# Attention stage: reordering the value matmuls on the tensor engine and the output-residual step on the vector engine within each group step

A Trainium2 kernel in raw Bass, reviewed for correctness before it was run.

## The reference

~~~python
import math
import jax, jax.numpy as jnp
from jax import lax
import numpy as np
D_MODEL = 1024
BATCH = 1
SEQ = 256
DEPTH = 2
DEC_BATCH = 1
DEC_SEQ = 1024
PAST_LEN = 256
GRID_W = 64
N_HEADS = 16
HEAD_DIM = D_MODEL // N_HEADS
WIN_H = 8
WIN_W = 16
Q_BW = WIN_W
KEY_BW = 2 * WIN_W
CTX_QBLOCK = 128
D_FF = ((8 * D_MODEL // 3 + 255) // 256) * 256
N_BANDS = 16
PE_DIM = 1 + 2 * N_BANDS
FILT_W = 64
MOD_SHIFT = 0.05
DECAY_MIN = math.log(1e2) / 1.5
DECAY_MAX = math.log(1e2) / 0.3
N_HY = (DEPTH + 1) // 2
N_NA = DEPTH // 2
ALPHA = (2 * DEPTH) ** 0.25
BETA = (8 * DEPTH) ** -0.25
LN_EPS = 1e-5
kernel_name = "hyena_natten_deepnorm_dit_step"
def layer_norm(x, g, b):
    xf = x.astype(jnp.float32)
    mu = jnp.mean(xf, axis=-1, keepdims=True)
    var = jnp.mean(jnp.square(xf - mu), axis=-1, keepdims=True)
    return ((xf - mu) * lax.rsqrt(var + LN_EPS) * g + b).astype(x.dtype)
def ada_params(cvec, w, b):
    m = (jax.nn.silu(cvec) @ w + b)[:, None, :]
    return jnp.split(m, 6, axis=-1)
def centred_conv3(z, w, b):
    zp = jnp.pad(z, ((0, 0), (1, 1), (0, 0)))
    return zp[:, :-2] * w[0] + zp[:, 1:-1] * w[1] + zp[:, 2:] * w[2] + b
def hyena_filters(L, pe_w1, pe_b1, pe_w2, pe_b2, pe_w3, sin_freq, decay):
    t = jnp.linspace(0.0, 1.0, L, dtype=jnp.float32)[:, None]
    w = (2.0 * math.pi / L) * jnp.arange(L, dtype=jnp.float32)[:, None]
    bands = jnp.linspace(1e-4, N_BANDS - 1, N_BANDS, dtype=jnp.float32)[None, :]
    feats = jnp.concatenate([t, jnp.cos(bands * w), jnp.sin(bands * w)], axis=-1)
    hdn = jnp.sin(sin_freq[0] * (feats @ pe_w1 + pe_b1))
    hdn = jnp.sin(sin_freq[1] * (hdn @ pe_w2 + pe_b2))
    k = (hdn @ pe_w3).astype(jnp.float32) * (jnp.exp(-t * jnp.abs(decay)) + MOD_SHIFT)
    return k[:, :D_MODEL], k[:, D_MODEL:]
def bidir_long_conv(v, k_fwd, k_bwd, bias):
    L = v.shape[1]
    k_circ = jnp.concatenate([k_fwd, jnp.zeros((1, D_MODEL), jnp.float32), k_bwd[:0:-1]], axis=0)
    kf = jnp.fft.rfft(k_circ, axis=0)
    vf = jnp.fft.rfft(v.astype(jnp.float32), n=2 * L, axis=1)
    y = jnp.fft.irfft(vf * kf[None], n=2 * L, axis=1)[:, :L]
    return (y + v.astype(jnp.float32) * bias).astype(v.dtype)
def hyena_mixer(u, w_in, sconv_w, sconv_b, k_fwd, k_bwd, bias, w_out):
    z = centred_conv3(u @ w_in, sconv_w, sconv_b)
    x0, x1, v = jnp.split(z, 3, axis=-1)
    y = bidir_long_conv(v * x1, k_fwd, k_bwd, bias) * x0
    return y @ w_out
def split_heads(qkv):
    B, L, _ = qkv.shape
    qkv = qkv.reshape(B, L, 3, N_HEADS, HEAD_DIM).transpose(2, 0, 3, 1, 4)
    return qkv[0], qkv[1], qkv[2]
def merge_heads(o):
    B, H, L, d = o.shape
    return o.transpose(0, 2, 1, 3).reshape(B, L, H * d)
def na_context(h, w_qkv, w_out):
    B, S, _ = h.shape
    q, k, v = split_heads(h @ w_qkv)
    nb = S // CTX_QBLOCK
    qb = jnp.moveaxis(q.reshape(B, N_HEADS, nb, CTX_QBLOCK, HEAD_DIM), 2, 0) * HEAD_DIM ** -0.5
    def attend(qblk):
        s = jnp.einsum('bhqd,bhkd->bhqk', qblk, k).astype(jnp.float32)
        p = jax.nn.softmax(s, axis=-1).astype(v.dtype)
        return jnp.einsum('bhqk,bhkd->bhqd', p, v)
    o = jnp.moveaxis(lax.map(attend, qb), 0, 2).reshape(B, N_HEADS, S, HEAD_DIM)
    return merge_heads(o) @ w_out, k, v
def na_latent(h, k_ctx, v_ctx, w_qkv, rpb, w_out):
    B, L, _ = h.shape
    rows = L // GRID_W
    kh = min(WIN_H, rows)
    nj = GRID_W // Q_BW
    nk = kh * KEY_BW
    q, k, v = split_heads(h @ w_qkv)
    r = np.arange(rows)
    row0 = np.clip(r - kh // 2, 0, rows - kh)
    key_rows = row0[:, None] + np.arange(kh)[None, :]
    j = np.arange(nj)
    band0 = np.clip(j * Q_BW - WIN_W // 2, 0, GRID_W - KEY_BW)
    key_cols = band0[:, None] + np.arange(KEY_BW)[None, :]
    idx = (key_rows[:, None, :, None] * GRID_W + key_cols[None, :, None, :]).reshape(rows, nj, nk)
    kg = k[:, :, idx]
    vg = v[:, :, idx]
    qb = q.reshape(B, N_HEADS, rows, nj, Q_BW, HEAD_DIM) * HEAD_DIM ** -0.5
    q_cols = j[:, None] * Q_BW + np.arange(Q_BW)[None, :]
    win0 = np.clip(q_cols - WIN_W // 2, 0, GRID_W - WIN_W)
    kc = key_cols[:, None, :]
    col_ok = (kc >= win0[..., None]) & (kc < win0[..., None] + WIN_W)
    valid = np.broadcast_to(col_ok[:, :, None, :], (nj, Q_BW, kh, KEY_BW)).reshape(nj, Q_BW, nk)
    dr_i = (key_rows - r[:, None] + WIN_H - 1)[:, None, None, :, None]
    dc_i = np.clip(kc - q_cols[:, :, None] + WIN_W - 1, 0, 2 * WIN_W - 2)[None, :, :, None, :]
    bias = rpb[:, dr_i, dc_i].reshape(N_HEADS, rows, nj, Q_BW, nk).astype(jnp.float32)
    s_loc = jnp.einsum('bhrjqd,bhrjkd->bhrjqk', qb, kg).astype(jnp.float32) + bias[None]
    s_loc = jnp.where(valid, s_loc, -jnp.inf)
    s_ctx = jnp.einsum('bhrjqd,bhkd->bhrjqk', qb, k_ctx).astype(jnp.float32)
    p = jax.nn.softmax(jnp.concatenate([s_loc, s_ctx], axis=-1), axis=-1).astype(v.dtype)
    o = (jnp.einsum('bhrjqk,bhrjkd->bhrjqd', p[..., :nk], vg)
         + jnp.einsum('bhrjqk,bhkd->bhrjqd', p[..., nk:], v_ctx))
    o = o.reshape(B, N_HEADS, L, HEAD_DIM)
    return merge_heads(o) @ w_out
def swiglu(h, w_in, w_out):
    g, u = jnp.split(h @ w_in, 2, axis=-1)
    return (jax.nn.silu(g) * u) @ w_out
def setup_inputs(seed: int = 0) -> dict:
    key = jax.random.key(seed)
    ks = iter(jax.random.split(key, 40))
    f32 = jnp.float32
    def nrm(shape, scale):
        return jax.random.normal(next(ks), shape, f32) * scale
    D = D_MODEL
    return {
        "x_prompt": nrm((BATCH, SEQ, D), 1.0),
        "x_sample": nrm((DEC_BATCH, DEC_SEQ, D), 1.0),
        "cache_k": nrm((DEC_BATCH, N_NA, N_HEADS, PAST_LEN, HEAD_DIM), 1.0),
        "cache_v": nrm((DEC_BATCH, N_NA, N_HEADS, PAST_LEN, HEAD_DIM), 1.0),
        "c": nrm((DEC_BATCH, D), 1.0),
        "c_ctx": nrm((D,), 1.0),
        "ada_w": nrm((DEPTH, D, 6 * D), 0.5 * D ** -0.5),
        "ada_b": nrm((DEPTH, 6 * D), 0.02),
        "ln1_g": 1.0 + nrm((DEPTH, D), 0.02),
        "ln1_b": nrm((DEPTH, D), 0.02),
        "ln2_g": 1.0 + nrm((DEPTH, D), 0.02),
        "ln2_b": nrm((DEPTH, D), 0.02),
        "ffn_w_in": nrm((DEPTH, D, 2 * D_FF), D ** -0.5),
        "ffn_w_out": nrm((DEPTH, D_FF, D), BETA * D_FF ** -0.5),
        "hy_w_in": nrm((N_HY, D, 3 * D), D ** -0.5),
        "hy_sconv_w": nrm((N_HY, 3, 3 * D), 3 ** -0.5),
        "hy_sconv_b": nrm((N_HY, 3 * D), 0.02),
        "hy_pe_w1": nrm((N_HY, PE_DIM, FILT_W), PE_DIM ** -0.5),
        "hy_pe_b1": nrm((N_HY, FILT_W), 0.02),
        "hy_pe_w2": nrm((N_HY, FILT_W, FILT_W), FILT_W ** -0.5),
        "hy_pe_b2": nrm((N_HY, FILT_W), 0.02),
        "hy_pe_w3": nrm((N_HY, FILT_W, 2 * D), FILT_W ** -0.5),
        "hy_sin_freq": 1.0 + nrm((N_HY, 2, FILT_W), 0.1),
        "hy_decay": jax.random.uniform(next(ks), (N_HY, 2 * D), f32, DECAY_MIN, DECAY_MAX),
        "hy_bias": nrm((N_HY, D), 1.0),
        "hy_w_out": nrm((N_HY, D, D), BETA * D ** -0.5),
        "na_w_qkv": nrm((N_NA, D, 3 * D), D ** -0.5),
        "na_rpb": nrm((N_NA, N_HEADS, 2 * WIN_H - 1, 2 * WIN_W - 1), 0.1),
        "na_w_out": nrm((N_NA, D, D), BETA * D ** -0.5),
    }
def reference(x_prompt, x_sample, cache_k, cache_v, c, c_ctx, ada_w, ada_b, ln1_g, ln1_b, ln2_g, ln2_b,
              ffn_w_in, ffn_w_out, hy_w_in, hy_sconv_w, hy_sconv_b, hy_pe_w1, hy_pe_b1, hy_pe_w2, hy_pe_b2,
              hy_pe_w3, hy_sin_freq, hy_decay, hy_bias, hy_w_out, na_w_qkv, na_rpb, na_w_out):
    xp, xs = x_prompt, x_sample
    new_k, new_v = [], []
    for i in range(DEPTH):
        sh1_p, sc1_p, g1_p, sh2_p, sc2_p, g2_p = ada_params(c_ctx[None, :], ada_w[i], ada_b[i])
        sh1_s, sc1_s, g1_s, sh2_s, sc2_s, g2_s = ada_params(c, ada_w[i], ada_b[i])
        hp = xp * (1.0 + sc1_p) + sh1_p
        hs = xs * (1.0 + sc1_s) + sh1_s
        j = i // 2
        if i % 2 == 0:
            filt = (hy_pe_w1[j], hy_pe_b1[j], hy_pe_w2[j], hy_pe_b2[j], hy_pe_w3[j], hy_sin_freq[j], hy_decay[j])
            kf_p, kb_p = hyena_filters(xp.shape[1], *filt)
            kf_s, kb_s = hyena_filters(xs.shape[1], *filt)
            op = hyena_mixer(hp, hy_w_in[j], hy_sconv_w[j], hy_sconv_b[j], kf_p, kb_p, hy_bias[j], hy_w_out[j])
            os_ = hyena_mixer(hs, hy_w_in[j], hy_sconv_w[j], hy_sconv_b[j], kf_s, kb_s, hy_bias[j], hy_w_out[j])
        else:
            op, k_ctx, v_ctx = na_context(hp, na_w_qkv[j], na_w_out[j])
            new_k.append(k_ctx)
            new_v.append(v_ctx)
            os_ = na_latent(hs, cache_k[:, j], cache_v[:, j], na_w_qkv[j], na_rpb[j], na_w_out[j])
        xp = layer_norm(ALPHA * xp + g1_p * op, ln1_g[i], ln1_b[i])
        xs = layer_norm(ALPHA * xs + g1_s * os_, ln1_g[i], ln1_b[i])
        fp = swiglu(xp * (1.0 + sc2_p) + sh2_p, ffn_w_in[i], ffn_w_out[i])
        fs = swiglu(xs * (1.0 + sc2_s) + sh2_s, ffn_w_in[i], ffn_w_out[i])
        xp = layer_norm(ALPHA * xp + g2_p * fp, ln2_g[i], ln2_b[i])
        xs = layer_norm(ALPHA * xs + g2_s * fs, ln2_g[i], ln2_b[i])
    new_k_arr = jnp.stack(new_k, axis=1)
    new_v_arr = jnp.stack(new_v, axis=1)
    return (xp, xs, new_k_arr, new_v_arr)
_drawn_inputs = setup_inputs
def setup_inputs(seed=0):
    import zlib
    import numpy as np
    out = dict(_drawn_inputs(seed))
    spreads = {}
    factors = {'cache_k': 8.0, 'cache_v': 7.547, 'na_rpb': 64.0}
    for name, (base, spread) in spreads.items():
        noise = np.random.default_rng([zlib.crc32(name.encode()), seed]).standard_normal(out[name].shape)
        drawn = base * np.exp(spread * noise) if base else spread * noise
        out[name] = __import__('jax').numpy.asarray(drawn.astype(out[name].dtype))
    for name, factor in factors.items():
        out[name] = (out[name] * factor).astype(out[name].dtype)
    return out
~~~

## The kernel before

This version passed the check below.

Parts that the change does not touch are left out, as marked.

~~~python
import concourse.bass as bass
from concourse import mybir
from contextlib import ExitStack
import math
import numpy as np
F32 = mybir.dt.float32
F32R = mybir.dt.float32r
BF16 = mybir.dt.bfloat16
ALU = mybir.AluOpType
ACT = mybir.ActivationFunctionType
AX = mybir.AxisListType
D = 1024
KT = D // 128
LS, LP = 1024, 256
TOK = LS + LP
CHUNKS = ((0, 512), (512, 1024), (1024, TOK))
PARTS = ((0, LS), (LS, TOK))
DFF = 2816
FC = DFF // 256
NH, HD = 16, 64
GW = 64
ALPHA = (2 * 2) ** 0.25
EPS = 1e-5
FILT, PE_DIM = 64, 33
TWO_PI_HI = 6.28125
TWO_PI_LO = 2 * math.pi - TWO_PI_HI
MAGIC = 12582912.0
MASKED = -1e30
RPB_H, RPB_W = 23, 63
BANDS = (0, 8, 24, 32)
BIAS_X = (16, 8, 8, 0)
BIAS_T = (0, 1, 1, 2)
SH1, SC1, G1, SH2, SC2, G2 = range(6)
E_FILT, E_IN, E_FWD, E_INV, E_OUT, E_FFN, E_QKV = 20, 24, 9, 24, 8, 6 * FC, 24
def hyena_natten_step(nc, t):
    ctx = ExitStack()
    with ctx:
        names = [0]
        def sb(name, shape, dt=F32, where=ctx):
            names[0] += 1
            return where.enter_context(nc.sbuf_tensor(f"{name}_{names[0]}", shape, dt))
        def sem(name, where=ctx):
            names[0] += 1
            if where is ctx:
                return ctx.enter_context(nc.semaphore(f"{name}_{names[0]}"))
            handle = nc.alloc_semaphore(f"{name}_{names[0]}")
# ... lines 47 to 74 left out
        def dram(name, shape):
            return nc.dram_tensor(name, shape, F32).ap()
# ... lines 77 to 104 left out
        def products(pe, c, blocks, chunks, start=True, stop=True):
            for b, (blk, xh, xl, out) in enumerate(blocks):
                for term, (w, x) in enumerate(((wh, xh), (wh, xl), (wl, xh))):
                    for c0, c1 in chunks:
                        last = pe.matmul(out[:, c0:c1], w[:, c % 2, blk * 128:blk * 128 + 128], x[:, c0:c1],
                                         start=start and b == 0 and term == 0,
                                         stop=stop and b == len(blocks) - 1 and term == 2)
            return last
        def wsrc(w):
# ... lines 114 to 120 left out
        with stage() as st:
# ... lines 122 to 129 left out
            ps_mlp = st.enter_context(nc.psum_tensor("ps_mlp", [128, 1536], F32))
# ... lines 131 to 194 left out
        with stage() as st:
# ... lines 196 to 205 left out
            ps = [st.enter_context(nc.psum_tensor(f"ps_f{b}", [128, 512], F32)) for b in range(8)]
# ... lines 207 to 346 left out
        with stage() as st:
# ... lines 348 to 357 left out
            def _(dve):
                modulation(dve, coef, 0, SC1, SH1, None)
                for k in range(KT + 1):
                    if k < KT:
# ... lines 362 to 367 left out
                        ins.then_inc(xm_ok, 1)
                    if k % 2 == 0 and k:
                        dve.wait_ge(xm_ok, k)
                        dve.wait_ge(xh_ok, k)
# ... lines 372 to 392 left out
        with stage() as st:
# ... lines 394 to 396 left out
            pg = [st.enter_context(nc.psum_tensor(f"ps_in{g}", [128, 1536], F32)) for g in range(2)]
            pt = st.enter_context(nc.psum_tensor("ps_tr", [128, 512], F32))
            pa = st.enter_context(nc.psum_tensor("ps_ad", [128, 512], F32))
# ... lines 400 to 404 left out
            TR = ((0, 4, pt), (4, 8, pt), (8, 10, pa))
# ... lines 406 to 510 left out
            def _(pe):
# ... lines 512 to 528 left out
                with pe.Fori(0, 4) as i:
                    for cc in range(2):
                        for role in range(3):
# ... lines 532 to 537 left out
                            for k in range(KT):
                                if role == 2 and k == 7:
                                    pe.wait_ge(fold, i * 2 + (cc + 1))
                                    pe.wait_ge(tl_ok, 1 + i * 6 + (3 * cc - 1))
# ... lines 542 to 553 left out
        with stage() as st:
# ... lines 555 to 557 left out
            pf = [st.enter_context(nc.psum_tensor(f"ps_fw{g}", [128, 2048], F32)) for g in range(2)]
# ... lines 559 to 648 left out
        with stage() as st:
# ... lines 650 to 654 left out
            pi = [st.enter_context(nc.psum_tensor(f"ps_iv{g}", [128, 1536], F32)) for g in range(2)]
# ... lines 656 to 689 left out
            def _(pool):
                split_lo(pool, e0)
                split_lo(pool, e0 + 1)
                def step(c, i):
                    for j in range(3):
                        n = 3 * c + j + 2
                        split_lo(pool, e0 + n, i, 6, 512 if n < E_INV and n % 3 == 2 else 1024)
                rounds(step, pool)
            @block.scalar
            def _(act):
# ... lines 700 to 707 left out
                def step(c, i):
                    for j in range(3):
                        n = 3 * c + j + 2
                        split_hi(act, e0 + n, i, 6, 512 if n < E_INV and n % 3 == 2 else 1024)
                        act.wait_ge(w_used, at(e0 + 3 * c + j + 1, i, 6))
                        if j == 1:
# ... lines 714 to 769 left out
        def stage_out(layer, e0, xt, s1, s2):
            with stage() as st:
                sq = sb("sq", [128, 2, TOK], F32, st)
                pg = [st.enter_context(nc.psum_tensor(f"ps_out{layer}{g}", [128, 1536], F32)) for g in range(2)]
# ... lines 774 to 831 left out
        def stage_norm(layer, ln, xt, s1, s2, then):
            with stage() as st:
# ... lines 834 to 837 left out
                pm = st.enter_context(nc.psum_tensor(f"ps_mean{layer}{ln}", [128, 1536], F32))
                pv = st.enter_context(nc.psum_tensor(f"ps_sq{layer}{ln}", [128, 1536], F32))
# ... lines 840 to 844 left out
                if groups:
                    awr = sb("ada_raw2", [128, 2, 4, 512], F32, st)
                    row = sb("ada_row", [2, 512], F32, st)
                    pa = st.enter_context(nc.psum_tensor(f"ps_ar{ln}", [128, 512], F32))
                    pt = st.enter_context(nc.psum_tensor(f"ps_at{ln}", [128, 512], F32))
# ... lines 850 to 866 left out
                def _(pe):
# ... lines 868 to 877 left out
                    for g in range(groups):
                        if g:
                            pe.wait_ge(row_ok, g)
                        for half in range(2):
                            pe.wait_ge(a_in[half], 16 * g + 16)
                            for k in range(4):
                                last = pe.matmul(pa[0:2, :], silc[:, 4 * half + k, :], awr[:, half, k, :],
                                                 start=half == 0 and k == 0, stop=half == 1 and k == 3)
                            last.then_inc(pe_a, 1)
                        if g:
# ... lines 888 to 919 left out
                def _(dve):
# ... lines 921 to 934 left out
                    for k in range(KT + 1):
                        if k < KT:
# ... lines 937 to 940 left out
                            dve.tensor_tensor(xn[:, k % 2, :], xn[:, k % 2, :], rstd[:, :], ALU.mult).then_inc(xn_ok, 1)
                        if k >= 1 and then != "end":
                            if k >= 3:
                                dve.wait_ge(xl_ok, k - 2)
# ... lines 945 to 964 left out
        def stage_ffn(layer, e0, xt, s1, s2, last_stage):
            with stage() as st:
# ... lines 967 to 970 left out
                pg = [st.enter_context(nc.psum_tensor(f"ps_ff{layer}{g}", [128, 1536], F32)) for g in range(2)]
# ... lines 972 to 982 left out
                def _(sp):
                    def load(n, e, r):
                        for j in range(n):
                            if last_stage and r is None and e + 2 + j >= e0 + E_FFN:
                                continue
                            load_entry(sp, e + 2 + j, wsrc(at(e + 2 + j - wsh, r, 12)), r, 12)
                    rounds(lambda i, e, r: load(4, e, r), lambda i, e, r: load(2, e, r), sp)
                @block.scalar
                def _(act):
                    def step_in(i, e, r):
                        for k in range(2):
                            act.wait_ge(w_used, at(e + 2 * k + 1, r, 12))
                            if not (r is None and k == 0):
                                act.wait_ge(gated, at(2 * i + k, r, 4))
                            act.activation(sg[:, :], pg[0][:, 0:TOK], ACT.Silu).then_inc(silu, 1)
# ... lines 998 to 1001 left out
                    def step_out(i, e, r):
# ... lines 1003 to 1005 left out
                        else:
                            for m in range(8):
# ... lines 1008 to 1010 left out
                                act.activation((sg, hf)[m % 2][:, :], xt[:, m, :], ACT.Square).then_inc(sq_ok, 1)
                                if m % 4 == 3 and not last_stage:
                                    split_hi(act, e + 2 + m // 4)
                    rounds(step_in, step_out, act)
                @block.gpsimd
                def _(pool):
# ... lines 1017 to 1024 left out
                    def step_out(i, e, r):
# ... lines 1026 to 1028 left out
                        else:
                            for m in range(8):
                                pool.wait_ge(out_ok, 8 + 8 * i + m + 1)
                                pool.wait_ge(s1_ok, m + 1)
                                pool.tensor_tensor(s1[:, :], s1[:, :], xt[:, m, :], ALU.add).then_inc(s1_ok, 1)
                                if m % 4 == 3 and not last_stage:
                                    split_lo(pool, e + 2 + m // 4)
                    rounds(step_in, step_out, pool)
                @block.vector
                def _(dve):
                    dve.sem_inc(out_ok, 8)
                    dve.memset(s2[:, :], 0.0).then_inc(s2_ok, 1)
                    def step_in(i, e, r):
                        for k in range(2):
                            dve.wait_ge(w_used, at(e + 2 * k + 2, r, 12))
                            dve.wait_ge(silu, at(2 * i + k + 1, r, 4))
                            if not (r is None and k == 0):
                                dve.wait_ge(hl_ok, at(2 * i + k, r, 4))
                            dve.tensor_tensor(hf[:, :], sg[:, :], pg[1][:, 0:TOK], ALU.mult).then_inc(gated, 1)
                    def step_out(i, e, r):
                        for m in range(8):
# ... lines 1050 to 1059 left out
                            ins.then_inc(out_ok, 1)
                            if r is None and m >= 1:
                                dve.wait_ge(sq_ok, m)
                                dve.wait_ge(s2_ok, m)
# ... lines 1064 to 1071 left out
                def _(pe):
                    def step_in(i, e, r):
                        for j in range(4):
                            pe.wait_ge(w_split, at(e + j + 1, r, 12))
                            if j < 2 and r is not None:
                                pe.wait_ge((silu, gated)[j], at(2 * i, r, 4))
                                pe.wait_ge(out_ok, at(8 * (i - 1) + 7 + j, r, 16))
# ... lines 1079 to 1082 left out
                    def step_out(i, e, r):
                        pe.wait_ge(hl_ok, at(2 * i + 2, r, 4))
                        for m in range(8):
                            if m % 4 == 0:
                                pe.wait_ge(w_split, at(e + m // 4 + 1, r, 12))
                            if m < 2 and r is not None:
                                pe.wait_ge((silu, gated)[m], at(2 * i + 4, r, 4))
                            elif m < 2:
# ... lines 1091 to 1097 left out
        def stage_qkv(e0):
            with stage() as st:
# ... lines 1100 to 1106 left out
                pg = [st.enter_context(nc.psum_tensor(f"ps_qkv{g}", [128, 1536], F32)) for g in range(2)]
                pv = [st.enter_context(nc.psum_tensor(f"ps_v{g}", [128, 512], F32)) for g in range(2)]
# ... lines 1109 to 1113 left out
                EV = e0 + 16
# ... lines 1115 to 1192 left out
                def _(act):
# ... lines 1194 to 1230 left out
                    for n in range(20):
# ... lines 1232 to 1235 left out
                        if n == 0:
                            act.wait_ge(z_out[0], 1 + 32 * 4 + 48 * 4)
                            act.wait_ge(z_out[1], 1 + 32 * 4 + 48 * 4)
                        elif m >= 2 and h == 0:
                            act.wait_ge(v_out[m % 2], 16 * (m // 2))
                        act.activation(zv[m % 2][:, 4 * h:4 * h + 4, 0, :],
# ... lines 1242 to 1272 left out
                def _(pe):
# ... lines 1274 to 1283 left out
                    for n in range(20):
# ... lines 1285 to 1289 left out
                        for k in range(KT):
# ... lines 1291 to 1293 left out
                            for term, (x, w) in enumerate(((xh, vwh), (xh, vwl), (xl, vwh))):
                                last = pe.matmul(pv[h][:, :], x, w[:, k, 512 * h:512 * h + 512],
                                                 start=k == 0 and term == 0, stop=k == KT - 1 and term == 2)
                        last.then_inc(v_mm, 1)
        def layer_rest(layer, e0):
# ... lines 1299 to 1310 left out
        with stage() as st:
            U, G = 20, 10
# ... lines 1313 to 1323 left out
            ps_s = [st.enter_context(nc.psum_tensor(f"ps_s{b}", [128, 1024], F32)) for b in range(2)]
            ps_l = [st.enter_context(nc.psum_tensor(f"ps_l{b}", [128, 512], F32)) for b in range(2)]
            ps_c = st.enter_context(nc.psum_tensor("ps_c", [128, 512], F32))
            ps_o = st.enter_context(nc.psum_tensor("ps_o", [128, 512], F32))
# ... lines 1328 to 1375 left out
            def scored(g, last):
                return not (last and g >= G - 1)
            @block.sync
            def _(sp):
                def load_qk(pair, hh):
                    rows = slice(64 * hh, 64 * hh + 64)
                    for hl in range(2):
                        for half in range(2):
                            sp.dma_start(qq[64 * half:64 * half + 64, hh, hl, :].bitcast(F32),
                                         q_d[hl, pair, rows, :]).then_inc(kq_in[hh], 16)
                    for hl in range(2):
# ... lines 1387 to 1409 left out
                        sp.wait_ge(mk_ok, 1)
                    sp.dma_start(pb[:, :, :].rearrange("p a b -> p (a b)")[:, 0:1152],
                                 flat[:, 1152 * n:1152 * n + 1152]).then_inc(m_in, 16)
                    if n == 0:
                        load_bias(0, 0)
                for n in (0, 4, 1, 2, 3, 5):
                    load_v(0, n)
                load_qk(0, 1)
                load_bias(0, 1)
                with sp.Fori(1, 8) as i:
                    sp.wait_ge(s_mm, unit_at(i, 10 - U))
                    load_qk(i, 0)
                    sp.wait_ge(bm_ok, local_at(i, 8 - 16))
                    load_bias(i, 0)
                    for n in range(3):
                        sp.wait_ge(pv_mm, group_at(i, PV0 + 6 + n - G))
                        load_v(i, n)
                    sp.wait_ge(s_mm, unit_at(i, 20 - U))
                    load_qk(i, 1)
                    sp.wait_ge(bm_ok, local_at(i, 16 - 16))
                    sp.wait_ge(pv_mm, group_at(i, PV0 + 9 - G))
                    load_v(i, 4)
                    load_v(i, 3)
                    load_bias(i, 1)
                    sp.wait_ge(pv_mm, group_at(i, PV0 + 10 - G))
                    load_v(i, 5)
            @block.tensor
            def _(pe):
                def scores(i, u):
                    hh, j, half = unit(u)
                    if u % 10 == 0:
                        pe.wait_ge(kq_in[hh], i * 96 + (96 * (u // U) + 96))
                    if u >= 2:
                        pe.wait_ge(sm_ok, unit_at(i, u - 1))
                    out = ps_s[u % 2]
                    c0 = LS + 128 * half if j is None else 256 * j + 128 * half
                    if j is None:
                        parts = ((out[:, 0:256], kk[:, hh, LS:TOK]),)
                    else:
                        k = kk[:, hh, 0:LS]
                        parts = ((out[:, 0:256], kk[:, hh, TOK:1536]),
                                 (out[:, 256:512].rearrange("p (r c) -> p r c", c=32), grid(k, 4 * half, 8, BANDS[j], 32)),
                                 (out[:, 512:640].rearrange("p (r c) -> p r c", c=32), grid(k, 4 * half + 8, 4, BANDS[j], 32)))
                    for dst, keys in parts:
                        for hl in range(2):
                            last = pe.matmul(dst, qq[:, hh, hl, c0:c0 + 128], keys, start=hl == 0, stop=hl == 1)
                    last.then_inc(s_mm, 1)
                def turn(dst, u, b):
                    return pe.transpose(dst, pb[:, u % U % 3, 128 * b:128 * b + 128], ident[:, :])
                def turn_local(i, u):
                    pe.wait_ge(pn_ok, unit_at(i, u + 1))
                    if u >= 2:
                        pe.wait_ge(ll_ok, local_at(i, locals_before(u - 1)))
                    for b in range(3):
                        last = turn(ps_l[u % 2][:, 128 * b:128 * b + 128], u, 2 + b)
                    last.then_inc(tl_mm, 1)
                def turn_ctx(i, g):
                    if g:
                        pe.wait_ge(lc_ok, group_at(i, g))
                    for half in range(2):
                        pe.wait_ge(pn_ok, unit_at(i, 2 * g + half + 1))
                        for b in range(2):
                            last = turn(ps_c[:, 256 * b + 128 * half:256 * b + 128 * half + 128], 2 * g + half, b)
                        last.then_inc(tc_mm, 1)
                def mix(i, g):
                    hh, j, _ = unit(2 * g)
                    if g == 0:
                        pe.wait_ge(v_in[4], i * 16 + 16)
                    if hh == 0:
                        if j is None:
                            pe.wait_ge(v_in[5], i * 16 + 16)
                        else:
                            pe.wait_ge(v_in[j], i * 64 + 64)
                    if j is not None:
                        pe.wait_ge(ll_ok, local_at(i, locals_before(2 * g + 2)))
                    pe.wait_ge(lc_ok, group_at(i, g + 1))
                    pe.wait_ge(ol_ok, group_at(i, OL0 + g))
                    s, c = 6 * (g % 2), 14 + 4 * (g % 2)
                    v0 = 16 if j is not None else 18
                    uses = [(v0, c, 0, 256)]
                    if j is not None:
                        uses += [(4 * j, s, 0, 128), (4 * j + 3, s + 7, 128, 128), (4 * j + 1, s + 2, 0, 256),
                                 (4 * j + 2, s + 4, 0, 256)]
                    uses += [(v0 + 1, c + 2, 0, 256)]
                    for n, (b, x0, q0, nq) in enumerate(uses):
                        for term, (hl, x) in enumerate(((0, pth), (0, ptl), (1, pth))):
                            last = pe.matmul(ps_o[:, q0:q0 + nq], vt[:, b, hl, :],
                                             x[:, x0:x0 + nq // 128, :].rearrange("p a b -> p (a b)"),
                                             start=n == 0 and term == 0, stop=n == len(uses) - 1 and term == 2)
                    last.then_inc(pv_mm, 1)
                def prologue():
                    pe.sem_inc(pv_mm, PV0)
                    scores(0, 0)
                    scores(0, 1)
                def step(i, g, last):
                    for half in range(2):
                        if scored(g, last):
                            scores(i, 2 * g + 2 + half)
                        if local(2 * g) and not (last and g == G):
                            turn_local(i, 2 * g + half)
                    if not (last and g == G):
                        turn_ctx(i, g)
                    if g:
                        mix(i, g - 1)
                run(pe, prologue, step)
            @block.scalar
            def _(act):
                def exps(i, u):
                    p, q = pb[:, u % U % 3, 0:width(u)], stat[:, u % 4, :]
                    act.wait_ge(sm_ok, unit_at(i, u + 1))
                    act.activation(p, p, ACT.Exp, scale=-1.0, bias=q[:, 0:1], accum_out=q[:, 1:2]).then_inc(p_exp, 1)
                def high_local(i, u):
                    act.wait_ge(tl_mm, local_at(i, locals_before(u) + 1))
                    if u >= 2:
                        act.wait_ge(pv_mm, group_at(i, PV0 + u // 2 - 1))
                    act.activation(p_loc(pth, u), ps_l[u % 2][:, 0:384].rearrange("p (b n) -> p b n", n=128),
                                   ACT.Copy).then_inc(hl_ok, 1)
                def high_ctx(i, g):
                    act.wait_ge(tc_mm, unit_at(i, 2 * g + 2))
                    if g:
                        act.wait_ge(pv_mm, group_at(i, PV0 + g - 1))
                    act.activation(p_ctx(pth, g), ps_c[:, :].rearrange("p (b n) -> p b n", n=128),
                                   ACT.Copy).then_inc(hc_ok, 1)
                def out_high(i, g):
                    act.wait_ge(pv_mm, group_at(i, PV0 + g + 1))
                    dst, src = views(a_h, i, g)
                    act.activation(dst, src, ACT.Copy).then_inc(oh_ok, 1)
                def prologue():
                    for n in range(2):
                        act.wait_ge(m_in, 16 * n + 16)
                        act.activation(mask[:, :, :].rearrange("p a b -> p (a b)")[:, 1152 * n:1152 * n + 1152],
                                       pb[:, :, :].rearrange("p a b -> p (a b)")[:, 0:1152], ACT.Copy).then_inc(mk_ok, 1)
                    exps(0, 0)
                    exps(0, 1)
                def step(i, g, last):
                    turned = not (last and g == G)
                    if turned and local(2 * g):
                        high_local(i, 2 * g)
                    if scored(g, last):
                        exps(i, 2 * g + 2)
                    if turned and local(2 * g):
                        high_local(i, 2 * g + 1)
                    if turned:
                        high_ctx(i, g)
                    if scored(g, last):
                        exps(i, 2 * g + 3)
                    if g:
                        out_high(i, g - 1)
                run(act, prologue, step)
            @block.gpsimd
            def _(pool):
                def bias_mask(i, u):
                    if not local(u):
                        return
                    hh, j, half = unit(u)
                    if u >= 2:
                        pool.wait_ge(sm_ok, unit_at(i, u - 1))
                    if u % 10 == 0:
                        pool.wait_ge(b_in[hh], i * 128 + (128 * (u // U) + 128))
                    x = BIAS_X[j]
                    pool.tensor_tensor(bm[:, u % 2, 256:640].rearrange("p (r c) -> p r c", c=32),
                                       mask[:, 3 * half + BIAS_T[j], :].rearrange("p (r c) -> p r c", c=32),
                                       backwards(bias[:, hh, 4 * half:4 * half + 12, 31 - x:63 - x]),
                                       ALU.subtract).then_inc(bm_ok, 1)
                def norm(i, u):
                    p = pb[:, u % U % 3, 0:width(u)]
                    pool.wait_ge(rr_ok, unit_at(i, u + 1))
                    pool.sem_inc(turn, 1)
                    pool.tensor_scalar(p, p, stat[:, u % 4, 2:3], 1.0, ALU.mult, ALU.mult).then_inc(pn_ok, 1)
                def prologue():
                    pool.memset(bm[:, :, 0:256], 0.0)
                    pool.wait_ge(mk_ok, 2)
                    for u in range(3):
                        bias_mask(0, u)
                    norm(0, 0)
                    bias_mask(0, 3)
                    norm(0, 1)
                def step(i, g, last):
                    for half in range(2):
                        if not (last and g >= G - 2):
                            bias_mask(i, 2 * g + 4 + half)
                        if scored(g, last):
                            norm(i, 2 * g + 2 + half)
                run(pool, prologue, step)
            @block.vector
            def _(dve):
                def minima(i, u):
                    w = width(u)
                    dve.wait_ge(s_mm, unit_at(i, u + 1))
                    if local(u):
                        dve.wait_ge(bm_ok, local_at(i, locals_before(u) + 1))
                    else:
                        dve.wait_ge(bm_ok, local_at(i, locals_before(u)))
                    before = u - (2 if u % U < 2 else 5 if u % U == 2 else 3)
                    if before >= 0:
                        dve.wait_ge(tc_mm, unit_at(i, before + 1))
                    dve.sem_inc(turn_v, 1)
                    dve.tensor_tensor_reduce(out=pb[:, u % U % 3, 0:w], in0=ps_s[u % 2][:, 0:w], in1=bm[:, u % 2, 0:w],
                                             scale=1.0, scalar=3.0e38, op0=ALU.add, op1=ALU.min,
                                             accum_out=stat[:, u % 4, 0:1]).then_inc(sm_ok, 1)
                def recip(i, u):
                    q = stat[:, u % 4, :]
                    dve.wait_ge(p_exp, unit_at(i, u + 1))
                    dve.reciprocal(q[:, 2:3], q[:, 1:2]).then_inc(rr_ok, 1)
                def low_local(i, u):
                    dve.wait_ge(hl_ok, local_at(i, locals_before(u) + 1))
                    dve.tensor_tensor(p_loc(ptl, u), ps_l[u % 2][:, 0:384].rearrange("p (b n) -> p b n", n=128),
                                      p_loc(pth, u).bitcast(F32), ALU.subtract).then_inc(ll_ok, 1)
                def low_ctx(i, g):
                    dve.wait_ge(hc_ok, group_at(i, g + 1))
                    dve.tensor_tensor(p_ctx(ptl, g), ps_c[:, :].rearrange("p (b n) -> p b n", n=128),
                                      p_ctx(pth, g).bitcast(F32), ALU.subtract).then_inc(lc_ok, 1)
                def out_low(i, g):
                    dve.wait_ge(oh_ok, group_at(i, g + 1))
                    dst, src = views(a_l, i, g)
                    hi = views(a_h, i, g)[0]
                    dve.tensor_tensor(dst, src, hi.bitcast(F32), ALU.subtract).then_inc(ol_ok, 1)
                def prologue():
                    dve.sem_inc(ol_ok, OL0)
                    minima(0, 0)
                    minima(0, 1)
                    recip(0, 0)
                    recip(0, 1)
                def step(i, g, last):
                    turned = not (last and g == G)
                    if scored(g, last):
                        minima(i, 2 * g + 2)
                    if g >= 2:
                        out_low(i, g - 2)
                    if turned and local(2 * g):
                        low_local(i, 2 * g)
                    if scored(g, last):
                        minima(i, 2 * g + 3)
                        recip(i, 2 * g + 2)
                    if turned and local(2 * g):
                        low_local(i, 2 * g + 1)
                    if turned:
                        low_ctx(i, g)
                    if scored(g, last):
                        recip(i, 2 * g + 3)
                    if g == G:
                        out_low(i, G - 1)
                run(dve, prologue, step)
        e0 = layer_rest(1, e0)
        assert e0 - wsh == t["w_all"].shape[0], (e0 - wsh, t["w_all"].shape)
def host_layout(inputs):
    f = np.float32
    g = {k: np.asarray(v) for k, v in inputs.items()}
    out = {}
    def cols(v):
        return v.reshape(-1, 128).T
    def entry(w):
        return w.reshape(-1, 128, 128).transpose(1, 0, 2).reshape(128, -1)
    def basis(b):
        e = np.zeros((128, 1024), f)
        x = entry(b.astype(f))
        e[:, :x.shape[1]] = x
        return e
    out["x"] = np.concatenate([g["x_sample"][0], g["x_prompt"][0]], 0).T.reshape(KT, 128, TOK)
    out["cvec"] = np.stack([g["c"][0], g["c_ctx"]], -1).reshape(8, 128, 2).transpose(1, 0, 2)
    conv = np.concatenate([g["hy_sconv_w"][0], g["hy_sconv_b"]], 0).reshape(4, 3, 8, 128)[:, [1, 2, 0]]
    conv = conv.transpose(3, 2, 1, 0).reshape(128, 96)
    ln = np.stack([g[n][l] for l in range(2) for n in ("ln1_g", "ln1_b", "ln2_g", "ln2_b")]).reshape(8, 8, 128)
    out["par"] = np.concatenate([conv, ln.transpose(2, 0, 1).reshape(128, 64), cols(g["hy_bias"][0]),
                                 cols(g["ada_b"].reshape(-1))], 1)
    out["ident"] = np.eye(128, dtype=f)
    out["ada"] = g["ada_w"][0].reshape(8, 128, 48, 128).transpose(2, 1, 0, 3).reshape(48, 128, 1024)
    out["ada_g"] = g["ada_w"].transpose(1, 0, 2).reshape(8, 128, 24, 512)[:, :, 10:].transpose(2, 1, 0, 3).reshape(14, 128, 4096)
    out["pe_w1"], out["pe_w2"] = g["hy_pe_w1"][0], g["hy_pe_w2"][0]
    out["fcol"] = np.stack([g["hy_pe_b1"][0], g["hy_pe_b2"][0], g["hy_sin_freq"][0, 0], g["hy_sin_freq"][0, 1]], 1)
    out["pe_w3"] = g["hy_pe_w3"][0].reshape(FILT, 2, 2, 512).transpose(2, 0, 1, 3)
    out["dec"] = np.broadcast_to(g["hy_decay"][0].reshape(2, 2, 512).transpose(1, 0, 2)[:, None], (2, 128, 2, 512))
    feats, negt = [], []
    for n in (LS, LP):
        order = np.concatenate([np.arange(0, n, 2), np.arange(1, n, 2)])
        tt = np.linspace(0.0, 1.0, n, dtype=f)[:, None]
        w = (f(2.0 * math.pi / n) * np.arange(n, dtype=f))[:, None]
        bands = np.linspace(1e-4, 15, 16, dtype=f)[None, :]
        feats.append(np.concatenate([tt, np.cos(bands * w), np.sin(bands * w)], -1)[order].T)
        negt.append(cols(-tt[order, 0]))
    out["feats"], out["negt"] = np.concatenate(feats, 1), np.concatenate(negt, 1)
    a_tiles = [np.arange(0, 256, 2), np.arange(1, 256, 2), np.arange(256, 512, 2), np.arange(257, 512, 2)]
    freq = a_tiles + [LS - 1 - a_tiles[a ^ 1] for a in range(4)]
    freq_p = [np.arange(128), LP - 1 - np.arange(128)]
    def angle(n, m, length):
        return np.outer(n, np.pi * (2 * m + 1) / (2 * length))
    filt = []
    for a in range(4):
        for fn in (np.cos, np.sin):
            n = np.concatenate([np.arange(0, LS, 2), np.arange(1, LS, 2)])
            filt.append(basis(fn(angle(n, freq[a], LS))))
    for fn in (np.cos, np.sin):
        n = np.concatenate([np.arange(0, LP, 2), np.arange(1, LP, 2)])
        filt.append(basis(fn(angle(n, freq_p[0], LP))))
    fwd = []
    for m in freq:
        x = angle(np.arange(LS // 2) + 0.5, m, LS)
        fwd.append(basis(np.concatenate([np.cos(x) + np.sin(x), np.cos(x) - np.sin(x)])))
    blocks = []
    for m in freq_p:
        x = angle(np.arange(LP // 2) + 0.5, m, LP)
        cas, cms, even = np.cos(x) + np.sin(x), np.cos(x) - np.sin(x), (m % 2 == 0)[None]
        blocks += [cas * even, cas * ~even, cms * ~even, cms * even]
    fwd.append(basis(np.concatenate(blocks)))
    inv = []
    for m in freq:
        x = angle(np.arange(LS // 2) + 0.5, m, LS).T
        inv += [np.cos(x) + np.sin(x), np.cos(x) - np.sin(x)]
    out["inv"] = (np.stack(inv, 1) / (2 * LS)).astype(f).reshape(128, 4, 2048).transpose(1, 0, 2)
    inv = []
    for m in freq_p:
        x = angle(np.arange(LP) + 0.5, m, LP).T
        inv += [np.cos(x) + np.sin(x), np.cos(x) - np.sin(x)]
    out["inv_p"] = (np.stack(inv, 1) / (2 * LP)).astype(f).reshape(128, 1024)
    def tiles(w):
        return w.reshape(8, 128, -1, 128).transpose(2, 1, 0, 3).reshape(-1, 128, 1024)
    w_in = tiles(g["hy_w_in"][0]).reshape(3, 8, 128, 1024)[[1, 2, 0]].transpose(1, 0, 2, 3).reshape(24, 128, 1024)
    def ffn(l):
        inn = tiles(g["ffn_w_in"][l]).reshape(2, FC, 2, 128, 1024).transpose(1, 2, 0, 3, 4).reshape(FC, 4, 128, 1024)
        o = g["ffn_w_out"][l].reshape(FC, 2, 128, 2, 4, 128).transpose(0, 3, 2, 4, 1, 5).reshape(FC, 2, 128, 1024)
        seq = [inn[0]]
        for i in range(1, FC):
            seq += [inn[i], o[i - 1]]
        return np.concatenate(seq + [o[FC - 1]])
    w_qkv = g["na_w_qkv"][0]
    out["w_all"] = np.concatenate([np.stack(filt), np.stack(filt), w_in, np.stack(fwd), tiles(g["hy_w_out"][0]), ffn(0),
                                   tiles(w_qkv[:, :2 * D]), w_qkv[:, 2 * D:].reshape(8, 128, 1024),
                                   tiles(g["na_w_out"][0]), ffn(1)])
    ck = g["cache_k"][0, 0]
# ... lines 1739 to 1743 left out
    mask = np.zeros((2, 3, 8, 16, 12, 32), f)
    for half in range(2):
        for j in (0, 1, 3):
            for r in range(8):
                row0 = min(max(8 * half + r - 4, 0), 8) - 4 * half
                for c in range(16):
                    col0 = min(max(16 * j + c - 8, 0), 48) - BANDS[j]
                    m = np.full((12, 32), -MASKED, f)
                    m[row0:row0 + 8, col0:col0 + 16] = 0
                    mask[half, BIAS_T[j], r, c] = m
    out["mask"] = mask.reshape(2, 3, 128, 384).transpose(2, 0, 1, 3).reshape(128, 6, 384)
    return {k: np.ascontiguousarray(v, dtype=f) for k, v in out.items()}
def kernel(**inputs):
# ... lines 1757 to 1760 left out
    t = {k: nc.dram_tensor("in_" + k, v.shape, F32, kind="ExternalInput").ap() for k, v in arrays.items()}
    outs = {"y": (KT, 128, TOK), "nk": (8, 128, LP), "nv": (LP, D)}
    for k, s in outs.items():
        t[k] = nc.dram_tensor("out_" + k, s, F32, kind="ExternalOutput").ap()
# ... lines 1765 to 1772 left out
~~~

## The change

The change issues `mix(i, g - 1)`, the probability-by-value matmuls of the previous group, between the two halves of a group step instead of at its end. The tensor engine then has useful work between the first and second score and transpose blocks, and the group output is ready for evacuation sooner. On the vector engine `out_low(i, g - 2)` moves to the head of the step, so the single output accumulator `ps_o` is released before the earlier `mix` asks for it. Arithmetic, buffers and semaphore totals stay as they were.

~~~diff
--- before.py
+++ after.py
@@ -1506,12 +1506,12 @@
                         if scored(g, last):
                             scores(i, 2 * g + 2 + half)
                         if local(2 * g) and not (last and g == G):
                             turn_local(i, 2 * g + half)
+                        if g and half == 0:
+                            mix(i, g - 1)
                     if not (last and g == G):
                         turn_ctx(i, g)
-                    if g:
-                        mix(i, g - 1)
                 run(pe, prologue, step)
             @block.scalar
             def _(act):
                 def exps(i, u):
@@ -1631,12 +1631,12 @@
                     recip(0, 0)
                     recip(0, 1)
                 def step(i, g, last):
                     turned = not (last and g == G)
+                    if g >= 2:
+                        out_low(i, g - 2)
                     if scored(g, last):
                         minima(i, 2 * g + 2)
-                    if g >= 2:
-                        out_low(i, g - 2)
                     if turned and local(2 * g):
                         low_local(i, 2 * g)
                     if scored(g, last):
                         minima(i, 2 * g + 3)
~~~

## The check

The check is the build for the chip, then a run in the instruction-level simulator with its race detector on. The run must end, and the outputs must be finite and agree with the reference within bounds. The ways it can end:

A. it passes
B. a data race: two accesses to the same memory (SBUF, PSUM or DRAM) that nothing orders, a PSUM bank conflict among them
C. a semaphore race: a wait that different increments can meet, or an increment or clear that is not ordered with a wait and can change what the wait sees
D. deadlock or hang: instructions wait on each other for ever, whether the build finds the cycle, the simulator stops, or the run times out
E. NaN or inf turns up in an output or on the way
F. wrong values: finite, but they differ from the reference by more than the check allows
G. a read of memory that was never written or still holds another tile's data, or an access out of bounds
H. the build refuses the kernel: no space, an operand or instruction that the hardware rules do not allow, or a check of the builder such as low-precision accumulation
I. the chip stops the program with an error

## The review, before the run

The body of `run` is not shown. The guards (`if g:`, `last and g == G`, `out_low(i, G - 1)` at `g == G`) fit a first step 0, then steps 1 to 10 per pair. That reading is used below.

**Deadlock (greatest risk).** In step g the PE now runs scores(2g+2), turn_local(2g), mix(g-1), scores(2g+3), turn_local(2g+1), turn_ctx(g). So mix(g-1) may wait on nothing that needs the later entries.
- `ll_ok` up to `locals_before(2g)` needs low_local(2g-1), in DVE step g-1.
- `lc_ok` at g needs low_ctx(g-1), also in DVE step g-1.
- `ol_ok` at OL0+g-1 needs out_low(g-2), now the first DVE instruction of step g.
- out_low(g-2) needs out_high(g-2), the last ACT item of step g-1. That waits for mix(g-2) in PE step g-1 and follows exps(2g+1), whose minima ran in DVE step g-1.

None of these points forward.

**The place that deserves the least trust is g = 9.** For `u % U < 2`, `minima` uses `before = u - 2`. So minima(20) waits for `tc_mm` at 19, the first half of turn_ctx(9), in the same PE step. The PE now reaches it only after mix(8), which needs out_low(7). With the old DVE order, minima(20) would precede out_low(7) and close a cycle. The second hunk issues out_low(7) first:
- mix(8) then goes.
- scores(21) needs only minima(19).
- turn_ctx(9) needs low_ctx(8) and norm(18)/norm(19), all from step 8.
- minima(20) and then minima(21) follow.

Ordinary odd units have the same shape: minima(2g+3) waits for turn_ctx(g), again behind mix(g-1), and out_low(g-2) precedes it.

**Pair boundary.** At g = 10, mix(9) needs out_low(8), at the head of the step. The trailing out_low(9) needs out_high(9), after exps(23), whose minima is earlier in that DVE step. Next, mix(i+1, 0) needs out_low(i, 9), which depends on nothing in step (i+1, 1).

**Loads.** `load_v(i,4)` waits for mix(i-1,8). `load_v(i,5)` waits for mix(i-1,9) and is first needed by mix(i,4). scores(i,20) needs `load_qk(i+1,0)`, gated by ten earlier score units. No SP wait asks for a later mix than before.

**Last pair.** At g = 9 and 10 `scored` is false, but the new `if g and half == 0` stands outside both inner conditions. mix(8) and mix(9) each run once, also for non-local groups.

**`ps_o`.** mix is the only writer; out_high and out_low read. out_low waits for `oh_ok`, and the next mix waits for `ol_ok`, so one accumulator suffices. Its `start`/`stop` chain remains contiguous.

**`pth`/`ptl`.** Even groups read blocks {0,2,3,4,5,7}; odd groups read {6,8,9,10,11,13}; context blocks start at 14 or 18. Group g may be written during mix(g-1), as before. Reuse by g+2 still waits through `pv_mm` at PV0+g+1, after mix(g).

**`ps_l`, `ps_c`, `ps_s`.** Their guards (`ll_ok`, `lc_ok`, `sm_ok`) are explicit and unmoved. With `ps_o`, the tensors fill eight separate banks, so no two share a bank.

**`pb` and `stat`.** `tc_mm` still follows both the local and context transposes of a unit on the in-order PE. minima(2g+2) now runs after an extra wait, so it loses no ordering. out_low gives up minima's waits, but it touches only `ps_o`, `a_h` and `a_l`, and `oh_ok` covers these.

**`vt`.** mix keeps its `v_in` waits; overwrites remain gated by `pv_mm`.

**Semaphores.** Each compute semaphore keeps one producing engine, the same number of increments and the same thresholds. Order within `pv_mm` and `ol_ok` is unchanged.

**Shapes and numerics.** Operands, dtypes and accumulation order are identical. The moved DVE instruction has one PSUM and one SBUF input, so the Trainium skill's VectorE rule about two SBUF inputs in different quadrants does not arise.

Chances: A 92%, B 2%, C 1%, D 3%, E 0.4%, F 0.6%, G 0.4%, H 0.4%, I 0.2%.

Forecast: A

## The result

The version passed the check. It also gave the right result on a Trainium2 chip.

## An earlier try

An earlier version of this change deadlocked:

~~~text
DeadlockException: Deadlock detected!
simulate(): machine quiescent with 43 timeline(s) still parked — deadlock:
  core 0 I-10305: parked on DeviceAcquire { device: Engine { engine: Activation, component: WAIT_STAGE }, role: OTHER, parts: DeviceParts { mask: 65535, mode: 0 } }
  core 0 I-10305: parked on SemWait { wait: SyncWait { sync_type: semaphore, id: 121, ant_name: Some("sm_ok_239"), wait_mode: sem_ge_reg, wait_value: None, wait_reg: Some("Activation_tmp_10302") }, receive_overhead_ns: 8 }
  core 0 I-10307: parked on DeviceAcquire { device: Engine { engine: Activation, component: WAIT_STAGE }, role: OTHER, parts: DeviceParts { mask: 65535, mode: 0 } }
  core 0 I-10626: parked on SemWait { wait: SyncWait { sync_type: semaphore, id: 121, ant_name: Some("sm_ok_239"), wait_mode: sem_ge_reg, wait_value: None, wait_reg: Some("Pool_tmp_10623") }, receive_overhead_ns: 35 }
  core 0 I-10628: parked on DeviceAcquire { device: Engine { engine: Pool, component: WAIT_STAGE }, role: OTHER, parts: DeviceParts { mask: 65535, mode: 0 } }
[cut]
~~~

From that version to this one:

~~~diff
--- before.py
+++ after.py
@@ -1626,22 +1626,22 @@
                     dve.tensor_tensor(dst, src, hi.bitcast(F32), ALU.subtract).then_inc(ol_ok, 1)
                 def prologue():
                     dve.sem_inc(ol_ok, OL0)
                     minima(0, 0)
                     minima(0, 1)
                     recip(0, 0)
                     recip(0, 1)
                 def step(i, g, last):
                     turned = not (last and g == G)
+                    if g >= 2:
+                        out_low(i, g - 2)
                     if scored(g, last):
                         minima(i, 2 * g + 2)
-                    if g >= 2:
-                        out_low(i, g - 2)
                     if turned and local(2 * g):
                         low_local(i, 2 * g)
                     if scored(g, last):
                         minima(i, 2 * g + 3)
                         recip(i, 2 * g + 2)
                     if turned and local(2 * g):
                         low_local(i, 2 * g + 1)
                     if turned:
                         low_ctx(i, g)
~~~

## Which parts matter

Each of these was run through the same check:

- the change without its part at lines 1510 to 1513 (from `if not (last and g == G):`) of the kernel before: passed the check
- the change without its part at lines 1635 to 1638 (from `if scored(g, last):`) of the kernel before: deadlocked ("DeadlockException: Deadlock detected! / simulate(): machine quiescent with 43 timeline(s) still parked — deadlock: /   core 0 I-10305: parked on DeviceAcquire { device: Engine { engine: Activation, component: WAIT_STAGE }, role: OTHER, parts: DeviceParts { mask: 65535, mode: 0 } }")

## Why

The PE hunk needs the DVE hunk. The earlier try had the PE hunk without the DVE hunk, and it deadlocked. Leaving the DVE part out of this version deadlocked too. Leaving the PE part out passed. So the early `mix` is safe only when `out_low(i, g - 2)` stands before `minima(i, 2 * g + 2)`.

**Where the cycle closes.** The body of `run` is left out. The guards fit a step 0 once and then steps 1 to 10 per pair.

- At g = 9 the DVE's first minima is unit 20. `before = u - (2 if u % U < 2 else 5 if u % U == 2 else 3)` gives 18, so it waits for `tc_mm` at 19.
- That increment is the first half of `turn_ctx(9)`.
- The changed PE step 9 issues `scores(20)`, `mix(8)`, `scores(21)`, `turn_ctx(9)`. The increment therefore stands behind `mix(8)`.
- `mix(8)` runs `pe.wait_ge(ol_ok, group_at(i, OL0 + g))`, which needs `out_low(7)`.
- In DVE step 9 of the earlier try, `minima(20)` stood ahead of `out_low(7)`.

The DVE thus waited at `minima(20)` for `turn_ctx(9)`, while the PE waited at `mix(8)`, ahead of `turn_ctx(9)`, for `out_low(7)`, which stood behind `minima(20)`. The parked list agrees: ACT and Pool both wait on `sm_ok_239`, which in the printed code only `minima` increments.

**Why the other steps do not close.** For 2g+2 outside the first three units of a pair, `before` is 2g-1. Its transposes are in PE step g-1. At g = 10, unit 22 looks back to unit 17, earlier still. `minima(2g+3)` does look into `turn_ctx(g)`, but `out_low(g-2)` precedes it in both DVE orders.

**Why the kernel before held.** Its PE step ran `turn_ctx(9)` ahead of `mix(8)`, so `minima(20)` needed nothing from `out_low(7)`.

**Why this version holds.** `out_low(7)` now heads DVE step 9. It waits for `oh_ok` from `out_high(7)`, the last ACT item of step 8, which waits for `mix(7)` in PE step 8. None of these needs `minima(20)`. Then `mix(8)`, `scores(21)`, `turn_ctx(9)` and `minima(20)` can follow. `turn_ctx(9)` also needs `low_ctx(8)` and norms 18 and 19, all in step 8.

**Data order.** `ps_o` has one writer, `mix`, and each next `mix` waits on `ol_ok`, behind the `oh_ok` wait of `out_low`. The reuse waits for `ps_l`, `ps_c`, `ps_s`, `pth` and `pb` are unchanged. The stage's six PSUM tensors (two in `ps_s`, two in `ps_l`, `ps_c`, `ps_o`) fill eight banks (4 + 2 + 1 + 1). The check with its race detector passed.

**Counts.** `if g and half == 0:` stands outside `scored` and `local`, so each group is mixed once, in the last pair as well. Nested under `if scored(g, last)`, it would drop the last mixes of the last pair (not run). Left in both places, it would add extra `pv_mm` increments (not run).

**Not settled.** The parked list is cut before any PE or DVE wait, and the waits shown use registers, so no printed value names unit 20. That comes from counting the code. No run shows whether the reorder is faster.

## On a chip

The version also gave the right result on a Trainium2 chip, so correctness is not left open for the run made there. The simulator pass alone would not vouch for chip timing: the Trainium skill's PSUM page says that two engines on one bank and quadrant at once raise an error on hardware, and here the semaphore waits in the code keep them apart.

## The review in hindsight

The forecast of A was right. The deciding step was "The place that deserves the least trust is g = 9", with the count that `minima(20)` waits for `tc_mm` at 19. The review went on: "With the old DVE order, minima(20) would precede out_low(7) and close a cycle." The earlier try and the run without the DVE part both deadlocked, as that sentence says.

The review also separated the general odd unit, where `out_low(g-2)` already precedes `minima(2g+3)`, from the wrap-around unit. It stated its reading of the left-out `run` as an assumption. The parked list, cut as it is, cannot confirm the exact unit, but it does not contradict it. No real flaw stands out.

## What to carry to other kernels

When work is moved earlier on one engine, list everything now behind it in that step, and check whether any wait on another engine needs one of those items before it releases the moved work. Check the wrap-around units separately: here the look-back is 2 instead of 3 for the first two units of a pair, and only there does the first minima of a step reach into the same PE step. A move on one engine can depend on a move on another: the DVE move alone passed, while the PE move alone deadlocked.
